# A change to a kernel

A Trainium2 kernel in raw Bass. Each change is traced through the code before it is run; then its result is given, and at the end why.

## The inputs

From the reference program:

~~~python
D_MODEL = 1024
BATCH = 1
SEQ = 512
DEPTH = 1
GRID_W = 64
NA_HEADS = 8
NA_HEAD_DIM = 64
NA_WIDTH = NA_HEADS * NA_HEAD_DIM
NA_WIN_ROWS = 8
NA_WIN_COLS = 16
DIFF_HEADS = 4
DIFF_HEAD_DIM = 64
DIFF_V_DIM = 2 * DIFF_HEAD_DIM
DIFF_QK = DIFF_HEADS * 2 * DIFF_HEAD_DIM
DIFF_WIDTH = DIFF_HEADS * DIFF_V_DIM
MIX_WIDTH = NA_WIDTH + DIFF_WIDTH
IN_WIDTH = 3 * NA_WIDTH + 2 * DIFF_QK + DIFF_WIDTH
IN_SPLITS = (NA_WIDTH, 2 * NA_WIDTH, 3 * NA_WIDTH, 3 * NA_WIDTH + DIFF_QK, 3 * NA_WIDTH + 2 * DIFF_QK)
ATTN_BLOCK = 128
T5_BUCKETS = 32
T5_MAX_DIST = 128
PEER_HEADS = 8
PEER_NKEYS = 128
PEER_N = PEER_NKEYS * PEER_NKEYS
PEER_DKEY = 256
PEER_TOPK = 16
PEER_CHUNK = 128
LN_EPS = 1e-5
DN_ALPHA = (2.0 * DEPTH) ** 0.25
DN_BETA = (8.0 * DEPTH) ** -0.25
NEG_BIG = -1e30
kernel_name = "hybrid_natten_diffattn_peer_encoder"
_drawn_inputs = setup_inputs
def setup_inputs(seed: int = 0) -> dict:
    key = jax.random.key(seed)
    ks = jax.random.split(key, 24)
    nrm = jax.random.normal
    f32 = jnp.float32
    d = D_MODEL
    return {
        "x": nrm(ks[0], (BATCH, SEQ, d), f32),
        "c": nrm(ks[1], (BATCH, d), f32),
        "w_ada": nrm(ks[2], (DEPTH, d, 6 * d), f32) * (0.2 * d ** -0.5),
        "b_ada": nrm(ks[3], (DEPTH, 6 * d), f32) * 0.01,
        "w_in": nrm(ks[4], (DEPTH, d, IN_WIDTH), f32) * d ** -0.5,
        "w_out": nrm(ks[5], (DEPTH, MIX_WIDTH, d), f32) * (MIX_WIDTH ** -0.5 * DN_BETA),
        "na_rpb": nrm(ks[6], (DEPTH, NA_HEADS, 2 * NA_WIN_ROWS - 1, 2 * NA_WIN_COLS - 1), f32) * 0.1,
        "t5_bias": nrm(ks[7], (T5_BUCKETS, DIFF_HEADS), f32) * 0.1,
        "lambda_q1": nrm(ks[8], (DEPTH, DIFF_HEAD_DIM), f32) * 0.1,
        "lambda_k1": nrm(ks[9], (DEPTH, DIFF_HEAD_DIM), f32) * 0.1,
        "lambda_q2": nrm(ks[10], (DEPTH, DIFF_HEAD_DIM), f32) * 0.1,
        "lambda_k2": nrm(ks[11], (DEPTH, DIFF_HEAD_DIM), f32) * 0.1,
        "diff_subln": 1.0 + 0.02 * nrm(ks[12], (DEPTH, DIFF_V_DIM), f32),
        "ln1_g": 1.0 + 0.02 * nrm(ks[13], (DEPTH, d), f32),
        "ln1_b": 0.02 * nrm(ks[14], (DEPTH, d), f32),
        "w_query": nrm(ks[15], (DEPTH, d, PEER_HEADS * PEER_DKEY), f32) * d ** -0.5,
        "sub_keys": nrm(ks[16], (DEPTH, 2, PEER_NKEYS, PEER_DKEY // 2), f32) * (PEER_DKEY // 2) ** -0.5,
        "expert_down": nrm(ks[17], (DEPTH, PEER_N, d), f32) * d ** -0.5,
        "expert_up": nrm(ks[18], (DEPTH, PEER_N, d), f32) * DN_BETA,
        "ln2_g": 1.0 + 0.02 * nrm(ks[19], (DEPTH, d), f32),
        "ln2_b": 0.02 * nrm(ks[20], (DEPTH, d), f32),
    }
def setup_inputs(seed=0):
    import zlib
    import numpy as np
    out = dict(_drawn_inputs(seed))
    spreads = {}
    factors = {'na_rpb': 2.71,
     'lambda_k1': 4.971,
     'lambda_q2': 5.427,
     'diff_subln': 2.797,
     'ln2_g': 2.835,
     'ln2_b': 2.949}
    for name, (base, spread) in spreads.items():
        noise = np.random.default_rng([zlib.crc32(name.encode()), seed]).standard_normal(out[name].shape)
        drawn = base * np.exp(spread * noise) if base else spread * noise
        out[name] = __import__('jax').numpy.asarray(drawn.astype(out[name].dtype))
    for name, factor in factors.items():
        out[name] = (out[name] * factor).astype(out[name].dtype)
    return out
~~~

## The kernel

This version passes the check below. Parts that the changes do not touch are left out, as marked.

~~~python
import math
from contextlib import ExitStack
import numpy as np
import concourse.bass as bass
from concourse import mybir
F32 = mybir.dt.float32
U32 = mybir.dt.uint32
ALU = mybir.AluOpType
ACT = mybir.ActivationFunctionType
AX_X = mybir.AxisListType.X
P = 128
D = 1024
SEQ = 512
TILES = SEQ // P
KB = D // P
HALF = 512
GRID_W = 64
GRID_H = SEQ // GRID_W
NA_HEADS, DH = 8, 64
WIN_ROWS, WIN_COLS = 8, 16
RPB_R, RPB_C = 2 * WIN_ROWS - 1, 2 * WIN_COLS - 1
DIFF_HEADS = 4
T5_BUCKETS, T5_MAX_DIST = 32, 128
PEER_HEADS, NKEYS, TOPK = 8, 128, 16
# ... lines 25 to 31 left out
COLS = P // GRID_H
# ... lines 33 to 35 left out
NA_ROW = NA_HEADS * RPB_R * 8
BANKS, ATT_BANKS = 6, 8
WSLOTS = 5
HEADS = TILES * PEER_HEADS
SETS = HEADS * TOPK
# ... lines 41 to 44 left out
STREAM = [("ada", i) for i in range(ADA_FIRST)]
# ... lines 46 to 48 left out
HEAD_ORDER = [0, 1, 8, 2, 3, 9, 4, 5, 10, 6, 7, 11]
ATT = [(t, h) for t in range(TILES) for h in HEAD_ORDER]
STREAM_LOADS = [len(range(i, CHUNKS, WSLOTS)) for i in range(WSLOTS)]
NA_SLOT = 0
T5_SLOT = 3
# ... lines 54 to 61 stand in the diff
NA_LOAD = [0, 1, 1, 2]
def key_blocks(a):
    return WINDOW // P if ATT[a][1] < NA_HEADS else SEQ // P
# ... lines 65 to 76 stand in the diff
    g += [("h_act" if k % 3 == 1 else "h_dve", (k,)) for k in range(KB)]
    for n, (kind, i) in enumerate(STREAM[ADA_FIRST:]):
        g += [(kind, (n + ADA_FIRST, i, b)) for b in range(4 if kind == "proj" else 1)]
        if n == 0:
            g += [("t5_line", (s,)) for s in range(2)]
            g += [("keys_t", ())]
    for a in range(len(ATT) + 3):
        if a < len(ATT):
            g += [("scores", (a, m)) for m in range(maps_of(a))]
        if 2 <= a < len(ATT) + 2:
            g += [("probs_t", (a - 2,))]
# ... lines 88 to 119 stand in the diff
    for _n, _step in enumerate(_steps):
        STEPS.setdefault(_first + _n // _rate, []).append(_step)
def ended_at(slot):
    return [g for g, k in STEPS.get(slot, []) if k in (None, KB - 1)]
GROUPS = FIRST_GROUPS + [g for i in range(SETS) for g in ended_at(i)]
INDEX = {g: i for i, g in enumerate(GROUPS)}
# ... lines 126 to 128 left out
def query_of(c, t):
    return next(("query", (c, 3, first, n)) for first, n in ((t, 1), (t - t % 2, 2))
                if ("query", (c, 3, first, n)) in INDEX)
def bank_at(g):
    if FIRST_ATTENTION <= g <= LAST_ATTENTION:
        return (g - FIRST_ATTENTION) % ATT_BANKS
    return g % BANKS if g < len(FIRST_GROUPS) else 4 + g % 2
def before_in_bank(g):
    return next((i for i in range(g - 1, -1, -1) if bank_at(i) == bank_at(g)), None)
def gather_order():
    order = []
    for at in range(SETS + UP_LAG):
        order += [("down", at)] if at < SETS else []
# ... lines 142 to 148 stand in the diff
    if _n < FIRST_GATHERS:
        _place = _n % FIRST_PLACES
    elif _n < FIRST_GATHERS + PLACES - FIRST_PLACES:
        _place = FIRST_PLACES + _n - FIRST_GATHERS
    else:
        _place = min(range(PLACES), key=lambda p: GATHERS.index(_held[p][-1]))
    PLACE_OF[_g] = _place
    LAST_USE[_g] = _held[_place][-1] if _held[_place] else None
    _held[_place].append(_g)
    USES[_g] = len(_held[_place])
def at_head(a, head):
    return a[:, head * TOPK:(head + 1) * TOPK]
# ... lines 161 to 163 left out
FIRST_PROJ = INDEX[("proj", (STREAM.index(("proj", IN_ORDER[0])), IN_ORDER[0], 0))]
LAST_PROJ = INDEX[("proj", (STREAM.index(("proj", IN_ORDER[-1])), IN_ORDER[-1], 3))]
LAST_ADA = INDEX[("ada", (STREAM.index(("ada", ADA_CHUNKS - 1)), ADA_CHUNKS - 1, 0))]
EVAC = [evacuated(g) for g in range(len(GROUPS))]
EVACS_DVE = sum(on_dve for on_dve, _ in EVAC)
# ... lines 169 to 171 left out
def build(nc, x, c, w_ada, b_ada, w_in, w_out, na_rpb, t5_bias, lambda_q1, lambda_k1, lambda_q2,
# ... lines 173 to 175 left out
    with ctx:
# ... lines 177 to 183 left out
        at = region_q + region_w
        ln_tmp = big[:, at:at + 2 * D].rearrange("p (a d) -> p a d", a=2)
        region_h = big[:, at + 2 * D:at + 2 * D + KB * SEQ]
        misc = big[:, at + 2 * D + KB * SEQ:at + 2 * D + KB * SEQ + 4096]
        region_qw = big[:, 0:region_q + region_w]
        region_v = sb("region_v", [P, TILES, D])
        mods = sb("mods", [P, 4, D])
# ... lines 191 to 193 left out
        expert_idx = sb("expert_idx", [P, TILES * PEER_HEADS * TOPK], U32)
# ... lines 195 to 206 left out
        ln2_rows = mods[:, 1:3, :]
# ... lines 208 to 213 left out
        mix_t = region_qw[:, 7168:8192].rearrange("p (k s) -> p k s", k=KB)
        diag = region_qw[:, 0:2048].rearrange("p (r m) -> p r m", r=TOPK)
        ln1_rows = region_qw[:, 2048:4096].rearrange("p (a d) -> p a d", a=2)
        u_t = region_qw[:, 4096:6144].rearrange("p (k s) -> p k s", k=KB)
        dots = region_qw[:, 6144:6656]
        gate_arg = sb("gate_arg", [P, PEER_HEADS * TILES * TOPK])
# ... lines 220 to 226 left out
        na_place_sb = mods[0:T5_BUCKETS, 0:2, :].rearrange("p t (e m) -> p (t e) m", m=2 * P)
        na_bias = w_flat[NA_SLOT].rearrange("p (i o h s) -> p i o h s", i=2, h=NA_HEADS, o=4)
        v_sb = region_v
        u_sb = region_h[:, :].rearrange("p (t d) -> p t d", t=TILES)
# ... lines 231 to 243 left out
        key_scores = misc[:, 0:2048].rearrange("p (t h n) -> p t h n", t=2, h=4)
        query_t = misc[:, 2048:3072].rearrange("p (b s) -> p b s", b=4)
        scratch = misc[:, 3072:3808]
        first_scratch = w_flat[T5_SLOT][:, DIFF_HEADS * T5_SPAN:DIFF_HEADS * T5_SPAN + 736]
        gate_exps = misc[:, 3808:3840].rearrange("p (r k) -> p r k", r=2)
        acts = misc[:, 3840:3872].rearrange("p (r k) -> p r k", r=2)
        weights = misc[:, 3872:3904].rearrange("p (r k) -> p r k", r=2)
        gate_sum = misc[:, 3904:3906]
# ... lines 252 to 257 left out
        mean_var = small[:, 34:36]
        var4 = small[:, 36:40]
        rstd4 = small[:, 40:44]
# ... lines 261 to 267 left out
        sums = ln_tmp[:, 0, :]
# ... lines 269 to 316 left out
        u_ready = sem("u_ready")
# ... lines 318 to 323 left out
        dot_done = sem("dot_done")
        gate_done = sem("gate_done")
        gelu_done = sem("gelu_done")
        weight_done = sem("weight_done")
        diag_done = sem("diag_done")
# ... lines 329 to 332 left out
        y_ready = sem("y_ready")
# ... lines 334 to 336 left out
        def _(sp):
# ... lines 338 to 400 left out
            sp.wait_ge(dve_evac, EVAC[INDEX[("scores", (ATT.index((0, NA_HEADS - 1)), 0))]][1])
            for i, v in enumerate((ln1_g, ln1_b)):
                sp.dma_start(ln1_first[:, i, :], v[0].partition_broadcast(P)).then_inc(ln1_in, 16)
            sp.wait_ge(u_ready, 1)
# ... lines 405 to 418 left out
            sp.wait_ge(u_ready, TILES)
            for i, v in enumerate((ln2_g, ln2_b)):
                sp.dma_start(ln2_rows[:, i, :], v[0].partition_broadcast(P)).then_inc(ln2_in, 16)
            load_query(2, ("query", (0, 3, 2, 2)))
            load_query(3, ("query", (1, 3, 2, 2)))
            for t in range(TILES):
                sp.wait_ge(y_ready, t + 1)
                for r in range(GRID_H):
                    sp.dma_start(out[0, r * GRID_W + t * COLS:r * GRID_W + (t + 1) * COLS, :],
                                 ln_tmp[r::GRID_H, 1, :]).then_inc(stored, 16)
            sp.wait_ge(stored, 16 * GRID_H * TILES)
        @block.gpsimd
        def _(pool):
            steps = [0]
            def link(ins):
                steps[0] += 1
                ins.then_inc(pool_step, 1)
                pool.wait_ge(pool_step, steps[0])
# ... lines 437 to 455 left out
            rows = (mean_var[:, 1:2], ln_var_eps, ln_rstd)
# ... lines 457 to 467 left out
            def wait_for_place(gather):
# ... lines 469 to 471 left out
                kind, at = before
                if kind == "down":
                    pool.wait_ge(dot_done, at + 1)
                else:
                    pool.wait_ge(up_done, at + 1)
# ... lines 477 to 479 left out
            for n, gather in enumerate(GATHERS):
                kind, at = gather
                place = PLACE_OF[gather]
                if kind == "down" and at % TOPK == 0:
                    pool.wait_ge(idx_ready, at // TOPK + 1)
# ... lines 485 to 487 left out
                nc.gpsimd.indirect_dma_start(
                    places[place], None, (expert_down if kind == "down" else expert_up)[0],
                    bass.IndirectOffsetOnAxis(expert_idx[:, at:at + 1], 0)).then_inc(place_in_use[place], 16)
        @block.tensor
        def _(pe):
# ... lines 493 to 509 left out
            def wait_for_bank(g):
                before = before_in_bank(g)
                if before is not None and GROUPS[g] != ("h_dve", (6,)):
                    on_dve, count = EVAC[before]
                    pe.wait_ge(dve_evac if on_dve else act_evac, count)
# ... lines 515 to 522 left out
            def query_part(ps, c, b, first, n, k):
                lo = (first % 2) * P
# ... lines 525 to 527 left out
            def u_columns(ps, t, s):
                pe.wait_ge(u_ready, t + 1)
# ... lines 530 to 539 left out
            def out_part(ps, t, s, k):
                if k == 0:
                    pe.wait_ge(act_evac, EVAC[INDEX[("mix_t", (t, 1))]][1])
# ... lines 543 to 546 left out
            def key_products(ps, c, t):
                lo = (t % 2) * P
# ... lines 549 to 553 left out
            for g, (kind, args) in enumerate(FIRST_GROUPS):
# ... lines 555 to 563 left out
                elif kind == "na_table":
# ... lines 565 to 569 left out
                    rows = ps[:, 0:NA_ROW // 2].rearrange("p (m e) -> p m e", e=8)
# ... lines 571 to 583 left out
                elif kind == "ada":
                    _, i, _ = args
# ... lines 586 to 606 left out
                elif kind == "scores":
# ... lines 608 to 615 left out
                    query = qk_t[part:part + DH, q_at, t * P:(t + 1) * P]
                    if h >= NA_HEADS:
                        last = product(ps[:, :], [(query, qk_t[part:part + DH, k_at, :])])
                    else:
                        for first, n, at in octet_runs(t):
                            last = nc.tensor.matmul(ps[:, at * OCTET:(at + n) * OCTET], query,
                                                    qk_t[part:part + DH, k_at, first * OCTET:(first + n) * OCTET],
# ... lines 623 to 632 left out
                elif kind == "values":
# ... lines 634 to 636 left out
                    lo, n = (h * DH, DH) if h < NA_HEADS else (HALF + (h - NA_HEADS) * P, P)
                    if h >= NA_HEADS:
                        last = product(ps[:, 0:n], [(probs_t[:, a % 2, k, :], v_sb[:, k, lo:lo + n]) for k in range(4)])
                    elif t in (0, TILES - 1):
                        last = product(ps[:, 0:n], [(probs_t[:, a % 2, k, :], v_sb[:, NEAR[t][2 * k] // 2, lo:lo + n])
                                                    for k in range(2)])
                    else:
                        if (t, h) == (1, 0):
                            pe.wait_ge(beside_ready, 4)
                        last = product(ps[:, 0:n], [(probs_t[:, a % 2, 0, :], v_sb[:, t, lo:lo + n]),
                                                    (probs_t[:, a % 2, 1, :], v_beside[:, t - 1, lo:lo + n])])
                elif kind == "mix_t":
# ... lines 649 to 652 left out
                elif kind == "u_t":
                    last = u_columns(ps, *args)
                elif kind == "u_first":
                    last = u_columns(ps, 0, *args)
                elif kind == "query":
                    c, b, first, n = args
                    if b == 0:
                        query_weights(c, first, n)
                    for k in range(KB):
                        last = query_part(ps, c, b, first, n, k)
                elif kind == "key_scores":
# ... lines 664 to 672 left out
            for at in range(SETS):
                t, h = HEAD_AT[at // TOPK]
                j = at % TOPK
                if t >= 2 and h == 0 and j == 0:
                    pe.wait_ge(sums_read, 2 * (t - 1))
                place = PLACE_OF["up", at]
                pe.wait_ge(diag_done, at + 1)
                pe.wait_ge(place_in_use[place], 16 * USES["up", at])
                for s in range(2):
                    last = nc.tensor.matmul(pair[t % 2][:, s * HALF:(s + 1) * HALF], diag[:, j, :],
                                            places[place][:, s * HALF:(s + 1) * HALF],
                                            start=(h == 0 and j == 0), stop=(h == PEER_HEADS - 1 and j == TOPK - 1))
                last.then_inc(up_done, 1)
                for group, k in STEPS.get(at, []):
                    kind, args = group
                    g = INDEX[group]
                    if k in (None, 0):
                        wait_for_bank(g)
                    if kind == "query":
# ... lines 692 to 696 left out
                    elif kind == "mix_t":
                        last = mix_columns(bank_of(g), *args)
                    elif kind == "u_t":
# ... lines 700 to 705 left out
        def _(act):
            act.wait_ge(dve_evac, EVAC[INDEX[("cols", ())]][1])
            nc.scalar.activation(c_exp, c_col, ACT.Exp, scale=-1.0).then_inc(c_exp_done, 1)
            def ln_deviation(n):
                act.wait_ge(ln_var, n + 1)
                nc.scalar.activation(ln_std[:, 0:1], mean_var[:, 1:2], ACT.Sqrt, bias=eps).then_inc(ln_dev, 1)
# ... lines 712 to 723 stand in the diff
                act.wait_ge(pe_group, g + 1)
                if kind == "u_first":
                    s, = args
                    dst = qk_t[:, 8 * s:8 * s + 4, P:2 * P]
                    ps = ps.rearrange("p (k s) -> p k s", k=4)
                elif kind == "mix_t":
# ... lines 730 to 732 left out
                    dst = qk_t[:, 8 * s:8 * s + 4, 0:P] if t == 0 else mix_t[:, 4 * s:4 * s + 4, :]
                    ps = ps.rearrange("p (k s) -> p k s", k=4)
                elif kind == "u_t":
                    t, s = args
                    lo = (t % 2) * P
                    dst = u_t[:, 4 * s:4 * s + 4, lo:lo + P]
                    ps = ps.rearrange("p (k s) -> p k s", k=4)
                elif kind == "query":
                    c, b, first, n = args
                    lo = (first % 2) * P
                    dst = query_t[:, b, lo:lo + n * P] if (c, first) != (0, 0) else query_first[:, b, :]
                    ps = ps[:, 0:n * P]
                else:
                    c, t = args
                    dst = key_scores[:, t % 2, 2 * (c % 2):2 * (c % 2) + 2, :]
                    ps = ps.rearrange("p (h n) -> p h n", h=2)
                    before = [POS_OF[t, h - 4] if c >= 2 else POS_OF[t - 2, h + 4] for h in (2 * c, 2 * c + 1)
                              if c >= 2 or t >= 2]
                    if before:
                        act.wait_ge(idx_ready, max(before) + 1)
# ... lines 753 to 758 stand in the diff
                if kind == "scores":
                    a, m = args
                    h = ATT[a][1]
                    slot = (a % 3) * 2 + m
# ... lines 763 to 775 left out
                if kind == "na_table" and args[0] == 2:
                    act.wait_ge(shift_ready, 1)
                    for t in range(TILES):
                        nc.scalar.activation(x_norm[:, t, :], x_sb[:, t, :], ACT.Identity, bias=shift4[:, t:t + 1],
                                             scale=rstd4[:, t:t + 1]).then_inc(norm_ready, 1)
# ... lines 781 to 788 left out
                if kind == "na_table":
# ... lines 790 to 792 left out
                    dst = na_stage[:, j // 2, (j % 2) * NA_ROW // 2:(j % 2 + 1) * NA_ROW // 2]
                elif kind == "t5_line":
# ... lines 795 to 797 left out
                    dst = t5_line[:, s * HALF:(s + 1) * HALF]
                elif kind == "keys_t":
                    ps = ps[:, 0:2 * NKEYS]
                    dst = keys_t[:, :, :].rearrange("p a n -> p (a n)")
                elif kind == "proj":
                    _, which, b = args
                    if (which, b) == (0, 0):
                        act.wait_ge(na_written, 16)
                    if which % 3 == 2:
                        dst = v_sb[:, b, (which // 3) * HALF:(which // 3 + 1) * HALF]
                    else:
                        dst = qk_t[:, (which // 3) * 8 + (which % 3) * 4 + b, :]
                        if which in (0, 3, 4):
                            order = "p (o e r) -> p o r e" if which != 4 else "p (r o e) -> p o r e"
                            dst = dst.rearrange(order, e=8, r=GRID_H)
# ... lines 813 to 815 left out
                elif kind == "probs_t":
                    a, = args
                    ps = ps[:, 0:key_blocks(a) * P]
                    dst = probs_t[:, a % 2, 0:key_blocks(a), :].rearrange("p k s -> p (k s)")
                nc.scalar.activation(dst, ps, ACT.Copy, scale=scale).then_inc(act_evac, 1)
# ... lines 821 to 827 left out
                          .then_inc(beside_ready, 1)
                        nc.scalar.activation(v_beside[OCTET:P, t - 1, :], v_sb[OCTET:P, t - 1, 0:HALF], ACT.Copy)\
                          .then_inc(beside_ready, 1)
                if (kind, args) == ("t5_line", (1,)):
# ... lines 832 to 840 stand in the diff
                    nc.scalar.activation(diag[:, j, :], ident[:, :], ACT.Copy,
                                         scale=weights[:, head % 2, j:j + 1]).then_inc(diag_done, 1)
                    for group in ended_at(at - EVAC_AFTER):
                        if group[0] not in ON_DVE:
                            evacuate(INDEX[group])
# ... lines 846 to 862 stand in the diff
        @block.vector
        def _(dve):
            v = nc.vector
            steps = [0]
            norms = [0]
            def link(ins):
                steps[0] += 1
                ins.then_inc(dve_step, 1)
                dve.wait_ge(dve_step, steps[0])
# ... lines 872 to 875 left out
            def ln_step(t, step):
                x1, tmp = x_sb[:, t, :], ln_tmp[:, 0, :]
                rows = ln1_first if t == 0 else ln1_rows
                rstd = ln_rstd if t == 0 else ln_std[:, 1:2]
                if step in (0, 4):
                    statistics(x1)
                elif step in (1, 5):
                    v.bn_aggr(mean_var, stats[:, :, :]).then_inc(var_ready if t == 0 else ln_var, 1)
                elif step in (2, 6):
                    if t == 0:
                        rsqrt_var(1)
# ... lines 887 to 899 stand in the diff
                    dve.wait_ge(ln1_in, 32 * (t + 1))
                if (t, s) == (0, 0):
                    dve.wait_ge(dve_evac, EVAC[LAST_ADA][1])
                y = ln_tmp[:, 1, s * HALF:(s + 1) * HALF]
                xs = x_sb[:, t, s * HALF:(s + 1) * HALF]
                dve.wait_ge(pe_group, g + 1)
                v.tensor_tensor(y, bank_of(g), mods[:, 0, s * HALF:(s + 1) * HALF], ALU.mult).then_inc(dve_evac, 1)
                dve.wait_ge(dve_evac, EVAC[g][1])
                link(v.scalar_tensor_tensor(out=xs, in0=xs, scalar=ALPHA, in1=y, op0=ALU.mult, op1=ALU.add))
# ... lines 909 to 911 left out
            def scale_heads(t):
                rsqrt_var(DIFF_HEADS)
                o4 = mixed[:, t, HALF:D].rearrange("p (h e) -> p h e", h=DIFF_HEADS)
                for i in range(DIFF_HEADS):
                    last = v.tensor_scalar(o4[:, i, :], o4[:, i, :], rstd4[:, i:i + 1], 1.0 - LAMBDA_INIT,
                                           ALU.mult, ALU.mult)
                link(last)
                v.tensor_tensor(o4, o4, subln[:, :].unsqueeze(1).to_broadcast([P, DIFF_HEADS, P]),
# ... lines 920 to 926 stand in the diff
                top_i = area[:, 544:576].bitcast(U32).rearrange("p (a k) -> p a k", a=2)
                top_if = area[:, 576:608].rearrange("p (a k) -> p a k", a=2)
                best_jf = area[:, 608:640].rearrange("p (a k) -> p a k", a=2)
                best_ju = area[:, 640:672].bitcast(U32).rearrange("p (a k) -> p a k", a=2)
                found = area[:, 672:704].rearrange("p (a k) -> p a k", a=2)
                best_v = area[:, 704:720]
                best_j = area[:, 720:736].bitcast(U32)
                h0, h1 = key_scores[:, t % 2, h % 4, 0:NKEYS], key_scores[:, t % 2, h % 4, NKEYS:2 * NKEYS]
                lo = 0 if step < 3 else 8
                top, where = top_v[:, :, lo:lo + 8], top_i[:, :, lo:lo + 8]
                if step == 0 and head % 2 == 0:
                    dve.wait_ge(act_evac, EVAC[INDEX[("key_scores", (h // 2, t))]][1])
                if step in (0, 3):
                    v.max(top[:, 0, :], h0)
                    link(v.max(top[:, 1, :], h1))
                elif step in (1, 4):
                    v.max_index(where[:, 0, :], top[:, 0, :], h0)
                    link(v.max_index(where[:, 1, :], top[:, 1, :], h1))
                elif step == 2:
                    v.match_replace(h0, top[:, 0, :], h0, REMOVED)
                    link(v.match_replace(h1, top[:, 1, :], h1, REMOVED))
                elif step == 5:
                    link(v.tensor_tensor(cand.rearrange("p (i j) -> p i j", i=TOPK),
                                         top_v[:, 0, :].unsqueeze(2).to_broadcast([P, TOPK, TOPK]),
                                         top_v[:, 1, :].unsqueeze(1).to_broadcast([P, TOPK, TOPK]), ALU.add))
                elif step == 6:
                    link(v.max(best_v[:, 0:8], cand))
                elif step == 7:
                    link(v.max_index(best_j[:, 0:8], best_v[:, 0:8], cand))
                elif step == 8:
                    link(v.match_replace(cand, best_v[:, 0:8], cand, REMOVED))
                elif step == 9:
                    link(v.max(best_v[:, 8:16], cand))
                elif step == 10:
                    link(v.max_index(best_j[:, 8:16], best_v[:, 8:16], cand))
                elif step == 11:
# ... lines 963 to 965 left out
                elif step == 12:
                    link(v.tensor_copy(best_jf, best_ju))
                elif step == 13:
                    link(v.tensor_tensor(match.rearrange("p a k e -> p (a k) e"),
                                         best_jf.rearrange("p a k -> p (a k)").unsqueeze(2)
                                         .to_broadcast([P, 2 * TOPK, TOPK]),
                                         iota16[:, :].unsqueeze(1).to_broadcast([P, 2 * TOPK, TOPK]), ALU.is_equal))
                elif step == 14:
                    link(v.tensor_tensor(match, match, top_if.unsqueeze(2).to_broadcast([P, 2, TOPK, TOPK]), ALU.mult))
                elif step == 15:
                    link(v.tensor_reduce(found, match, AX_X, ALU.add))
                    link(v.tensor_tensor(at_head(gate_arg, head), best_v, best_v[:, 0:1].to_broadcast([P, TOPK]),
                                         ALU.subtract))
                    v.scalar_tensor_tensor(out=at_head(expert_idx, head), in0=found[:, 0, :], scalar=float(NKEYS),
                                           in1=found[:, 1, :], op0=ALU.mult, op1=ALU.add).then_inc(idx_ready, 1)
# ... lines 981 to 1001 left out
            link(v.reciprocal(c_exp, c_exp))
            v.tensor_tensor(c_exp, c_exp, c_col, ALU.mult).then_inc(c_ready, 1)
            dve.wait_ge(c_ready, 1)
            rsqrt_var(TILES)
            v.scalar_tensor_tensor(out=shift4[:, :], in0=mean_var4[:, :, 0], scalar=-1.0, in1=rstd4,
                                   op0=ALU.mult, op1=ALU.mult).then_inc(shift_ready, 1)
            def sum_chunk(n):
                at = STREAM.index(("ada", n))
                dve.wait_ge(w_in_slot[at % WSLOTS], 16 * (at // WSLOTS + 1))
                if n >= ADA_FIRST + 2:
                    dve.wait_ge(dve_evac, EVAC[INDEX[("ada", (STREAM.index(("ada", n - 2)), n - 2, 0))]][1])
                acc = first_sum[:, n, :] if n < ADA_FIRST else ada_sum[:, n % 2, :]
                w = w_slot[at % WSLOTS]
                ks = ADA_ON_DVE[n] if n < ADA_FIRST else KB
                link(v.tensor_scalar(acc, w[:, 0, :], c_exp[:, 0:1], None, ALU.mult))
                for k in range(1, ks):
                    last = v.scalar_tensor_tensor(out=acc, in0=w[:, k, :], scalar=c_exp[:, k:k + 1], in1=acc,
                                                  op0=ALU.mult, op1=ALU.add)
# ... lines 1020 to 1025 left out
            v.tensor_tensor(mod_cols[:, 0:KB], mod_ps[:, 0:KB], cols[:, KB:2 * KB], ALU.add)
            v.scalar_tensor_tensor(out=mod_cols[:, KB:2 * KB], in0=mod_ps[:, KB:2 * KB], scalar=1.0,
                                   in1=cols[:, 2 * KB:3 * KB], op0=ALU.add, op1=ALU.add).then_inc(mod_ready, 1)
            dve.wait_ge(mod_ready, 1)
            dve.wait_ge(consts, 2)
            for g, (kind, args) in enumerate(FIRST_GROUPS):
                ps = bank_of(g)
                if kind == "ada":
                    at, n, _ = args
# ... lines 1035 to 1040 left out
                    dst = mods[:, part - 2, s * HALF:(s + 1) * HALF]
                    v.scalar_tensor_tensor(out=dst, in0=ps[:, :], scalar=0.0 if part == 3 else 1.0, in1=dst,
                                           op0=ALU.add, op1=ALU.add).then_inc(dve_evac, 1)
                elif kind == "h_dve":
                    k, = args
                    dve.wait_ge(pe_group, g + 1)
                    v.tensor_scalar(h_t[:, k, :], ps[:, :], mod_cols[:, KB + k:KB + k + 1], mod_cols[:, k:k + 1],
                                    ALU.mult, ALU.add).then_inc(dve_evac, 1)
                    if k == KB - 2:
                        dve.wait_ge(rows_in, 80)
                        for i in range(2):
                            v.tensor_tensor_reduce(out=lam_in[:, 2 * i, :], in0=lam_in[:, 2 * i, :],
                                                   in1=lam_in[:, 2 * i + 1, :], scale=1.0, scalar=0.0, op0=ALU.mult,
                                                   op1=ALU.add, accum_out=lam[:, i:i + 1]).then_inc(lam_sum, 1)
                        dve.wait_ge(lam_exp, 1)
                        link(v.tensor_tensor(neg_lambda, lam[:, 1:2], lam[:, 0:1], ALU.subtract))
                        link(v.tensor_scalar_add(neg_lambda, neg_lambda, -LAMBDA_INIT))
                        sum_chunk(ADA_FIRST)
                elif kind == "scores":
# ... lines 1060 to 1069 left out
                    if h < NA_HEADS:
                        bias = na_bias[:, NA_TABLE[t], :, h, :]
                        scored = ps[:, 0:keys].rearrange("p (o s) -> p o s", o=4)
                        dst = na_probs[:, a % 3, :].rearrange("p (o s) -> p o s", o=4)
                    else:
                        lo = (TILES - 1 - t) * COLS
                        bias = t5_bias_sb[:, h - NA_HEADS, lo:lo + SEQ]
                        scored, dst = ps[:, :], diff_raw[:, m, :]
                    dve.wait_ge(pe_group, g + 1)
                    v.tensor_tensor_reduce(out=dst, in0=scored, in1=bias, scale=1.0,
                                           scalar=3.0e38, op0=ALU.add, op1=ALU.min,
                                           accum_out=row_min[:, slot:slot + 1]).then_inc(dve_evac, 1)
                elif kind == "values":
# ... lines 1083 to 1085 left out
                    if h < NA_HEADS:
                        slot = (a % 3) * 2
                        v.tensor_scalar(mixed[:, t, h * DH:(h + 1) * DH], ps[:, 0:DH], row_inv[:, slot:slot + 1],
                                        None, ALU.mult).then_inc(dve_evac, 1)
                    else:
                        lo = HALF + (h - NA_HEADS) * P
                        slot = (a % 3) * 2
                        v.tensor_scalar(mixed[:, t, lo:lo + P], ps[:, 0:P], row_inv[:, slot:slot + 1],
                                        None, ALU.mult).then_inc(dve_evac, 1)
                    if h == NA_HEADS + DIFF_HEADS - 1:
                        dve.wait_ge(dve_evac, EVAC[g][1])
                        o = mixed[:, t, HALF:D]
                        sq = ln_tmp[:, 0, 0:HALF]
                        link(v.tensor_tensor(sq, o, o, ALU.mult))
                        link(v.tensor_reduce(var4, sq.rearrange("p (h e) -> p h e", h=DIFF_HEADS), AX_X, ALU.add))
# ... lines 1101 to 1107 left out
                if kind == "probs_t" and args[0] == len(ATT) - 2:
                    finish_maps(v, dve, link, dve_evac, len(ATT) - 1, row_inv, row_sum, exp_done, neg_lambda, ratio, diff_probs, diff_done)
                if kind == "out" and args[0] == 0:
                    add_mix(*args)
# ... lines 1112 to 1128 stand in the diff
                    dve.wait_ge(y_ready, t)
                for s in range(2):
                    half = slice(s * HALF, (s + 1) * HALF)
                    v.tensor_tensor(sums[:, half], pair[t % 2][:, half], mods[:, 3, half], ALU.mult)\
                     .then_inc(sums_read, 1)
                dve.wait_ge(sums_read, 2 * (t + 1))
                link(v.scalar_tensor_tensor(out=sums, in0=x_sb[:, t, :], scalar=ALPHA, in1=sums,
                                            op0=ALU.mult, op1=ALU.add))
                for s in range(2):
                    last = v.bn_stats(stats[:, s, :], sums[:, s * HALF:(s + 1) * HALF])
                link(last)
                v.bn_aggr(mean_var, stats[:, :, :]).then_inc(var2_ready, 1)
# ... lines 1141 to 1151 stand in the diff
                    if head > 0:
                        dve.wait_ge(dot_done, head * TOPK)
                    v.tensor_copy(u_cur[:, :], u_sb[:, t, :]).then_inc(u_copied, 1)
                    dve.wait_ge(u_copied, head // 4 + 1)
                for j in range(TOPK):
                    at = head * TOPK + j
                    place = PLACE_OF["down", at]
                    dve.wait_ge(place_in_use[place], 16 * USES["down", at])
# ... lines 1160 to 1181 stand in the diff
    lo = (a % 3) * 2
    n = maps_of(a)
    if a >= 3:
        dve.wait_ge(dve_evac, EVAC[INDEX[("values", (a - 3,))]][1])
    dve.wait_ge(exp_done, MAPS_BEFORE[a + 1])
    link(v.reciprocal(row_inv[:, lo:lo + n], row_sum[:, lo:lo + n]))
    if n == 2:
        link(v.scalar_tensor_tensor(out=ratio[:, lo:lo + 1], in0=row_inv[:, lo + 1:lo + 2], scalar=neg_lambda,
                                    in1=row_sum[:, lo:lo + 1], op0=ALU.mult, op1=ALU.mult))
        v.scalar_tensor_tensor(out=diff_probs[:, 0, :], in0=diff_probs[:, 1, :], scalar=ratio[:, lo:lo + 1],
                               in1=diff_probs[:, 0, :], op0=ALU.mult, op1=ALU.add).then_inc(diff_done, 1)
# ... lines 1193 to 1217 left out
def kernel(**inputs):
# ... lines 1219 to 1224 left out
    arrays, args = {}, []
    for name, a in given.items():
        arrays[f"in_{name}"] = a
        args.append(nc.dram_tensor(f"in_{name}", a.shape, mybir.dt.from_np(a.dtype), kind="ExternalInput").ap())
    args.append(nc.dram_tensor("out_x", (1, SEQ, D), F32, kind="ExternalOutput").ap())
# ... lines 1230 to 1232 left out
~~~

## The check

Each version is built for the chip and then run in the instruction-level simulator with its race detector on. The run must end, and the outputs must be finite and agree with the reference within bounds. A version can fail by a data race, a semaphore race, a deadlock, NaN or inf, wrong values, a read of memory that it has not written, or a refusal by the build. The simulator fills memory that was never written with NaN and refuses most reads of bytes that still belong to an earlier tile. The race detector takes semaphore waits and drains, with what follows from them, as order. Queue order serves between TensorE's matmuls and transposes, except in the row-tile case below; on another engine it does not order a compute instruction's write after an earlier compute instruction's read, whatever the distance. It also counts as data races, when nothing orders them, two engines on one PSUM bank and 32-partition quadrant, reads included; two matmuls from different row tiles of one tiling mode into one bank and quadrant; and two Pool instructions in which different Q7 cores both read or both write the same 16 partitions, the cores being counted from each operand's start partition. A wait on an engine's compute instruction covers its earlier compute instructions. Most reads of SBUF or PSUM bytes last written under another tensor's name are refused, padding included.

## Change 1, to the kernel above

~~~diff
--- before.py
+++ after.py
@@ -54,8 +54,8 @@
 OUT_SLOT = [2, 4]
 QUERY_SLOT = [1, 0, 1, 0]
 FIRST_PLACES, PLACES = 8, 16
-UP_LAG = TOPK + 3
-WEIGH_AT = 2
+QUARTER = 4
+UP_LAG = QUARTER + 3
 def maps_of(a):
     return 1 if ATT[a][1] < NA_HEADS else 2
 NA_TABLE = [0, 1, 1, 0]
@@ -65,12 +65,12 @@
 def octet_runs(t):
     near = NEAR[t]
     return [(near[0], 4, 0)] if t in (0, TILES - 1) else [(near[0], 3, 0), (near[3], 1, 3)]
-FIRST_TILE = {17: [("mix_t", (0, 0)), ("mix_t", (0, 1)), ("out", (0, 0))], 18: [("out", (0, 1))],
-              28: [("u_first", (0,)), ("u_first", (1,))],
-              30: [("query", (0, 0, 0, 1))], 31: [("query", (0, 1, 0, 1))], 32: [("query", (0, 2, 0, 1))],
-              33: [("query", (0, 3, 0, 1))], 34: [("key_scores", (0, 0))]}
-LN_FIRST = {19: (0,), 20: (1,), 21: (2,), 22: (3,), 23: (4,), 24: (5,), 25: (6, 7)}
-CHOOSE_FIRST = {36 + i: (2 * i, 2 * i + 1) for i in range(8)}
+FIRST_TILE = {16: [("mix_t", (0, 0)), ("mix_t", (0, 1)), ("out", (0, 0))], 17: [("out", (0, 1))],
+              25: [("u_first", (0,)), ("u_first", (1,))],
+              26: [("query", (0, 0, 0, 1))], 27: [("query", (0, 1, 0, 1))], 28: [("query", (0, 2, 0, 1))],
+              29: [("query", (0, 3, 0, 1))], 30: [("key_scores", (0, 0))]}
+LN_FIRST = {18: (0,), 19: (1,), 20: (2, 3, 4), 21: (5,), 22: (6, 7)}
+CHOOSE_FIRST = {32 + i: (i // 8, 2 * (i % 8)) for i in range(16)}
 def phase_a_groups():
     g = [("cols", ()), ("rpb_cols", ())]
     g += [("na_table", (j,)) for j in range(4)]
@@ -88,32 +88,33 @@
         if a >= 3:
             g += [("values", (a - 3,))]
         g += FIRST_TILE.get(a, [])
-    g += [("mix_t", (1, s)) for s in range(2)] + [("out", (1, s)) for s in range(2)]
+    g += [("mix_t", (1, s)) for s in range(2)] + [("out", (1, 0))]
     g += [("u_t", (0, s)) for s in range(2)]
     g += [("query", (1, b, 0, 1)) for b in range(4)] + [("key_scores", (1, 0))]
-    for t in (2, 3):
-        g += [("mix_t", (t, s)) for s in range(2)] + [("out", (t, s)) for s in range(2)]
     return g
 HEAD_AT = [(t, h) for pair in range(2) for half in range(2) for t in (2 * pair, 2 * pair + 1)
            for h in range(4 * half, 4 * half + 4)]
 POS_OF = {th: p for p, th in enumerate(HEAD_AT)}
 FIRST_GROUPS = phase_a_groups()
-SCHEDULE = [(0, 4, [("u_t", (1, s)) for s in range(2)]),
-            (4, 3, [("query", (0, b, 1, 1)) for b in range(4)]), (19, 1, [("key_scores", (0, 1))]),
-            (20, 3, [("query", (1, b, 1, 1)) for b in range(4)]), (35, 1, [("key_scores", (1, 1))]),
-            (36, 2, [("query", (2, b, 0, 2)) for b in range(4)]),
-            (55, 1, [("key_scores", (2, 0))]), (58, 1, [("key_scores", (2, 1))]),
-            (80, 2, [("query", (3, b, 0, 2)) for b in range(4)]), (99, 1, [("key_scores", (3, t)) for t in range(2)]),
-            (144, 1, [("u_t", (t, s)) for t in (2, 3) for s in range(2)]),
-            (150, 1, [("query", (0, b, 2, 2)) for b in range(4)]), (185, 1, [("key_scores", (0, t)) for t in (2, 3)]),
-            (190, 1, [("query", (1, b, 2, 2)) for b in range(4)]), (223, 1, [("key_scores", (1, t)) for t in (2, 3)]),
-            (230, 1, [("query", (2, b, 2, 2)) for b in range(4)]),
-            (264, 1, [("key_scores", (2, 2))]), (312, 1, [("key_scores", (2, 3))]),
-            (316, 1, [("query", (3, b, 2, 2)) for b in range(4)]), (349, 1, [("key_scores", (3, t)) for t in (2, 3)])]
+SCHEDULE = [(0, 1, [("out", (1, 1))]), (22, 4, [("u_t", (1, s)) for s in range(2)]),
+            (24, 4, [("query", (0, b, 1, 1)) for b in range(4)]), (34, 1, [("key_scores", (0, 1))]),
+            (38, 3, [("query", (1, b, 1, 1)) for b in range(4)]), (52, 1, [("key_scores", (1, 1))]),
+            (53, 1, [("mix_t", (2, s)) for s in range(2)]), (57, 1, [("out", (2, s)) for s in range(2)]),
+            (73, 2, [("query", (2, b, 0, 2)) for b in range(4)]), (91, 1, [("key_scores", (2, t)) for t in range(2)]),
+            (93, 1, [("mix_t", (3, s)) for s in range(2)]),
+            (97, 1, [("query", (3, b, 0, 2)) for b in range(4)]), (131, 1, [("key_scores", (3, t)) for t in range(2)]),
+            (135, 1, [("out", (3, s)) for s in range(2)]),
+            (172, 1, [("u_t", (t, s)) for t in (2, 3) for s in range(2)]),
+            (178, 1, [("query", (0, b, 2, 2)) for b in range(4)]), (212, 1, [("key_scores", (0, t)) for t in (2, 3)]),
+            (214, 1, [("query", (1, b, 2, 2)) for b in range(4)]), (248, 1, [("key_scores", (1, t)) for t in (2, 3)]),
+            (250, 1, [("query", (2, b, 2, 2)) for b in range(4)]),
+            (284, 1, [("key_scores", (2, 2))]), (324, 1, [("key_scores", (2, 3))]),
+            (326, 1, [("query", (3, b, 2, 2)) for b in range(4)]), (360, 1, [("key_scores", (3, t)) for t in (2, 3)])]
 EVAC_AFTER = 3
-LN_AT = {0: 1, 4: 2, 5: 3}
-ADD_AT = {7: ((1, 0), (1, 1)), 11: ((2, 0), (2, 1)), 17: ((3, 0), (3, 1))}
-RESIDUAL_AFTER = {13: 0, 17: 1, 29: 2}
+LN_FROM = {1: 21, 2: 88, 3: 168}
+ADD_AT = {8: (1, 0), 20: (1, 1), 76: (2, 0), 84: (2, 1), 154: (3, 0), 162: (3, 1)}
+RESIDUAL_AFTER = {12: 0, 16: 1, 28: 2}
+WEIGHED = [max(QUARTER * (n + 1), 13) for n in range(HEADS * QUARTER - 1)]
 STEPS = {}
 for _first, _rate, _groups in SCHEDULE:
     _steps = [(g, k) for g in _groups for k in (range(KB) if g[0] in ("query", "out") else (None,))]
@@ -142,7 +143,7 @@
         order += [("up", at - UP_LAG)] if at >= UP_LAG else []
     return order
 GATHERS = gather_order()
-FIRST_GATHERS = 20
+FIRST_GATHERS = 320
 PLACE_OF, LAST_USE, USES = {}, {}, {}
 _held = [[] for _ in range(PLACES)]
 for _n, _g in enumerate(GATHERS):
@@ -712,12 +713,14 @@
             def gate(head):
                 act.wait_ge(idx_ready, head + 1)
                 if head >= 2:
-                    act.wait_ge(weight_done, head - 1)
+                    act.wait_ge(weight_done, (head - 1) * QUARTER)
                 nc.scalar.activation(gate_exps[:, head % 2, :], at_head(gate_arg, head), ACT.Exp,
                                      accum_out=gate_sum[:, head % 2:head % 2 + 1]).then_inc(gate_done, 1)
-            def expert_gelu(head):
-                act.wait_ge(dot_done, (head + 1) * TOPK)
-                nc.scalar.activation(acts[:, head % 2, :], at_head(dots, head), ACT.Gelu).then_inc(gelu_done, 1)
+            def expert_gelu(head, q):
+                lo = q * QUARTER
+                act.wait_ge(dot_done, head * TOPK + lo + QUARTER)
+                nc.scalar.activation(acts[:, head % 2, lo:lo + QUARTER], at_head(dots, head)[:, lo:lo + QUARTER],
+                                     ACT.Gelu).then_inc(gelu_done, 1)
             def evacuate(g):
                 kind, args = GROUPS[g]
                 ps = bank_of(g)
@@ -753,6 +756,8 @@
                 nc.scalar.activation(dst, ps, ACT.Copy).then_inc(act_evac, 1)
             for g, (kind, args) in enumerate(FIRST_GROUPS):
                 ps = bank_of(g)
+                if (kind, args) == ("mix_t", (1, 1)):
+                    gate(0)
                 if kind in ("u_first", "mix_t", "u_t", "query", "key_scores"):
                     evacuate(g)
                     continue
@@ -832,9 +837,9 @@
                     act.wait_ge(act_evac, EVAC[g][1])
                     nc.scalar.dma_start(bass.AP(t5_scr, 0, [[D, DIFF_HEADS * T5_COPIES], [1, D]]), t5_line)\
                       .then_inc(t5_written, 16)
-            def diagonals(head):
-                act.wait_ge(weight_done, head + 1)
-                for j in range(TOPK):
+            def diagonals(head, q):
+                act.wait_ge(weight_done, head * QUARTER + q + 1)
+                for j in range(q * QUARTER, (q + 1) * QUARTER):
                     at = head * TOPK + j
                     if at >= TOPK:
                         act.wait_ge(up_done, at - TOPK + 1)
@@ -846,17 +851,18 @@
             def deviation(t):
                 act.wait_ge(var2_ready, t + 1)
                 nc.scalar.activation(rstd4[:, 0:1], mean_var[:, 1:2], ACT.Sqrt, bias=eps).then_inc(sqrt_done, 1)
-            gate(0)
-            ln_deviation(0)
-            ln_deviation(1)
+            deviation_before = {}
+            for n, (t, at) in enumerate(LN_FROM.items()):
+                deviation_before[(at + 1) // QUARTER] = 2 * n
+                deviation_before[(at + 5) // QUARTER] = 2 * n + 1
             for head in range(HEADS):
-                expert_gelu(head)
-                if head + 1 < HEADS:
-                    gate(head + 1)
-                diagonals(head)
-                if head + 1 in LN_AT:
-                    ln_deviation(2 * LN_AT[head + 1] - 2)
-                    ln_deviation(2 * LN_AT[head + 1] - 1)
+                for q in range(QUARTER):
+                    if head * QUARTER + q in deviation_before:
+                        ln_deviation(deviation_before[head * QUARTER + q])
+                    expert_gelu(head, q)
+                    diagonals(head, q)
+                    if q == 2 and head + 1 < HEADS:
+                        gate(head + 1)
                 if head in RESIDUAL_AFTER:
                     deviation(RESIDUAL_AFTER[head])
             deviation(TILES - 1)
@@ -887,13 +893,15 @@
                     else:
                         dve.wait_ge(ln_dev, 2 * t - 1 + step // 6)
                         link(v.reciprocal(ln_std[:, 1:2], ln_std[:, 0:1]))
-                    dst = x1 if step == 2 else tmp
-                    link(v.tensor_scalar(dst, x1, mean_var[:, 0:1], rstd, ALU.subtract, ALU.mult))
-                    link(v.tensor_tensor(dst, dst, rows[:, 0, :] if step == 2 else mods[:, 2, :], ALU.mult))
+                    link(v.scalar_tensor_tensor(out=x1 if step == 2 else tmp, in0=x1, scalar=mean_var[:, 0:1],
+                                                in1=rows[:, 0, :] if step == 2 else mods[:, 2, :],
+                                                op0=ALU.subtract, op1=ALU.mult))
                 elif step == 3:
-                    link(v.tensor_tensor(x1, x1, rows[:, 1, :], ALU.add))
+                    link(v.scalar_tensor_tensor(out=x1, in0=x1, scalar=rstd, in1=rows[:, 1, :],
+                                                op0=ALU.mult, op1=ALU.add))
                 elif step == 7:
-                    v.tensor_tensor(u_sb[:, t, :], tmp, mods[:, 1, :], ALU.add).then_inc(u_ready, 1)
+                    v.scalar_tensor_tensor(out=u_sb[:, t, :], in0=tmp, scalar=rstd, in1=mods[:, 1, :],
+                                           op0=ALU.mult, op1=ALU.add).then_inc(u_ready, 1)
             def add_mix(t, s):
                 g = INDEX[("out", (t, s))]
                 if s == 0 and t < 2:
@@ -920,7 +928,7 @@
                                 ALU.mult).then_inc(mixed_ready, 1)
             def choose(head, step):
                 t, h = HEAD_AT[head]
-                area = first_scratch if head == 0 else scratch
+                area = first_scratch if head < 2 else scratch
                 match = area[:, 0:512].rearrange("p (a k e) -> p a k e", a=2, k=TOPK)
                 cand = area[:, 0:256]
                 top_v = area[:, 512:544].rearrange("p (a k) -> p a k", a=2)
@@ -1112,17 +1120,21 @@
                 if kind == "scores" and args[1] == maps_of(args[0]) - 1:
                     for step in LN_FIRST.get(args[0], ()):
                         ln_step(0, step)
-                    for step in CHOOSE_FIRST.get(args[0], ()):
-                        choose(0, step)
-            def weigh(head):
-                k = head % 2
-                dve.wait_ge(gate_done, head + 1)
-                dve.wait_ge(gelu_done, head + 1)
-                link(v.reciprocal(gate_sum[:, k:k + 1], gate_sum[:, k:k + 1]))
-                if head >= 2:
-                    dve.wait_ge(diag_done, (head - 1) * TOPK)
-                v.scalar_tensor_tensor(out=weights[:, k, :], in0=gate_exps[:, k, :], scalar=gate_sum[:, k:k + 1],
-                                       in1=acts[:, k, :], op0=ALU.mult, op1=ALU.mult).then_inc(weight_done, 1)
+                    if args[0] in CHOOSE_FIRST:
+                        head, step = CHOOSE_FIRST[args[0]]
+                        choose(head, step)
+                        choose(head, step + 1)
+            def weigh(head, q):
+                k, lo = head % 2, q * QUARTER
+                if q == 0:
+                    dve.wait_ge(gate_done, head + 1)
+                    link(v.reciprocal(gate_sum[:, k:k + 1], gate_sum[:, k:k + 1]))
+                    if head >= 2:
+                        dve.wait_ge(diag_done, (head - 1) * TOPK)
+                dve.wait_ge(gelu_done, head * QUARTER + q + 1)
+                v.scalar_tensor_tensor(out=weights[:, k, lo:lo + QUARTER], in0=gate_exps[:, k, lo:lo + QUARTER],
+                                       scalar=gate_sum[:, k:k + 1], in1=acts[:, k, lo:lo + QUARTER],
+                                       op0=ALU.mult, op1=ALU.mult).then_inc(weight_done, 1)
             def residual(t):
                 dve.wait_ge(up_done, (POS_OF[t, PEER_HEADS - 1] + 1) * TOPK)
                 if t > 0:
@@ -1141,11 +1153,12 @@
             def finish(t):
                 dve.wait_ge(sqrt_done, t + 1)
                 link(v.reciprocal(rstd4[:, 1:2], rstd4[:, 0:1]))
-                link(v.tensor_scalar(sums, sums, mean_var[:, 0:1], rstd4[:, 1:2], ALU.subtract, ALU.mult))
-                link(v.tensor_tensor(sums, sums, ln2_rows[:, 0, :], ALU.mult))
+                link(v.scalar_tensor_tensor(out=sums, in0=sums, scalar=mean_var[:, 0:1], in1=ln2_rows[:, 0, :],
+                                            op0=ALU.subtract, op1=ALU.mult))
                 if t > 0:
                     dve.wait_ge(stored, 16 * GRID_H * t)
-                v.tensor_tensor(ln_tmp[:, 1, :], sums, ln2_rows[:, 1, :], ALU.add).then_inc(y_ready, 1)
+                v.scalar_tensor_tensor(out=ln_tmp[:, 1, :], in0=sums, scalar=rstd4[:, 1:2], in1=ln2_rows[:, 1, :],
+                                       op0=ALU.mult, op1=ALU.add).then_inc(y_ready, 1)
             for head in range(HEADS):
                 t, h = HEAD_AT[head]
                 if h % 4 == 0:
@@ -1160,22 +1173,24 @@
                     v.tensor_tensor_reduce(out=places[place], in0=places[place], in1=u_cur[:, :], scale=1.0,
                                            scalar=0.0, op0=ALU.mult, op1=ALU.add,
                                            accum_out=dots[:, at:at + 1]).then_inc(dot_done, 1)
-                    if j == WEIGH_AT and head > 0:
-                        weigh(head - 1)
-                    if j < TOPK // 2 and head + 1 < HEADS:
+                    for n in range(WEIGHED.count(at)):
+                        first = WEIGHED.index(at) + n
+                        weigh(first // QUARTER, first % QUARTER)
+                    if 0 < head < HEADS - 1 and j < TOPK // 2:
                         choose(head + 1, 2 * j)
                         choose(head + 1, 2 * j + 1)
-                    for group in ADD_AT.get(at, ()):
-                        add_mix(*group)
-                    if j >= TOPK // 2 and head in LN_AT:
-                        ln_step(LN_AT[head], j - TOPK // 2)
+                    if at in ADD_AT:
+                        add_mix(*ADD_AT[at])
+                    for row_tile, first in LN_FROM.items():
+                        if 0 <= at - first < 8:
+                            ln_step(row_tile, at - first)
                 if head in RESIDUAL_AFTER:
                     if RESIDUAL_AFTER[head] == 0:
                         dve.wait_ge(ln2_in, 32)
                     residual(RESIDUAL_AFTER[head])
                 if head - 1 in RESIDUAL_AFTER:
                     finish(RESIDUAL_AFTER[head - 1])
-            weigh(HEADS - 1)
+            weigh(HEADS - 1, QUARTER - 1)
             residual(TILES - 1)
             finish(TILES - 1)
 def finish_maps(v, dve, link, dve_evac, a, row_inv, row_sum, exp_done, neg_lambda, ratio, diff_probs, diff_done):
~~~

### Trace

Step 1, hunks in order.
- Constants: `UP_LAG = QUARTER + 3` = 7 (was 19); `WEIGH_AT` goes.
- `FIRST_TILE`, `LN_FIRST`, `CHOOSE_FIRST`: earlier slots; heads 0 and 1 are both chosen in the attention phase.
- `phase_a_groups`: `out (1,1)` and the mix/out groups of tiles 2 and 3 leave it for `SCHEDULE`.
- `SCHEDULE`, `LN_FROM`, `ADD_AT`, `RESIDUAL_AFTER`, `WEIGHED`: new positions, now per gather index.
- `FIRST_GATHERS` 20 to 320: `PLACE_OF`, `LAST_USE`, `USES`.
- ACT `gate`, `expert_gelu`, `diagonals`: quarters; `weight_done` and `gelu_done` count 4 per head; `gate(0)` moves to `mix_t (1,1)`.
- ACT main loop: quarters, with `ln_deviation` placed by `deviation_before`.
- DVE `ln_step`, `finish`: fused `scalar_tensor_tensor` forms.
- `choose`: `first_scratch` for heads 0 and 1.
- DVE `weigh`, main loop: quarters placed by `WEIGHED`.

Step 2, early choosing. `CHOOSE_FIRST` gives a = 32..39 to head 0 (steps 0..15) and a = 40..47 to head 1. `ATT` has 48 entries, so a = 47 exists. Head 1 reads `key_scores[:, 0, 1, :]`, part of `("key_scores", (0, 0))`; the head 0 wait on that evacuation precedes it on DVE. The scratch is reused behind linked instructions. `gate(0)` waits for `idx_ready` 1, issued at a = 39, before the last mix groups. No cycle here.

Step 3, the fused normalisation. Step 2 computes (x1 - mean) * gamma, and step 3 multiplies by `rstd` and adds the bias. Steps 6 and 7 do the same with `mods`. The result equals (x - mean) * rstd * gamma + beta. The operands are one `[P, 1]` scalar and two SBUF tensors over all partitions, both starting in quadrant 0. Algebra and order hold.

Step 4, LN deviations. `deviation_before` is {5: 0, 6: 1, 22: 2, 23: 3, 42: 4, 43: 5}. For tile 1, DVE issues `bn_aggr` at at = 22 and needs the deviation at at = 23. ACT runs deviation 0 before the gelu of quarter 5 (dots 20..23). ACT reaches that after the diagonals of quarter 4, whose weigh is at at = 20. DVE therefore does not need anything ACT holds behind its own wait. The tile 2 pair, 89 and 93, has the same form.

Step 5, the small two-deep buffers. `gate(head)` waits for `weight_done` (head - 1) * 4, which is every quarter of head - 2, before overwriting `gate_exps` and `gate_sum`. `expert_gelu(head, q)` follows that gate on ACT, so `acts` of head - 2 has been read. `weigh(head, 0)` waits for `diag_done` (head - 1) * 16 before rewriting `weights`. For head 2 these are 4 and 16, all of head 0. Covered by the printed waits.

Step 6, when weights appear. `WEIGHED` is `max(QUARTER * (n + 1), 13)`: n = 0, 1, 2 give 4, 8, 12, each raised to 13; n = 3 gives 16, n = 4 gives 20, and n = 126 gives 508. The DVE loop calls `weigh` only through `WEIGHED.count(at)`, after the dot of `at`, apart from the final call. At at = 13 it runs n = 0, 1, 2. So `weigh(0, 0)`, the first increment of `weight_done`, stands on DVE behind dots 0..13. Dot 13 waits on `place_in_use[place], 16 * USES["down", 13]`, hence on the gather `("down", 13)`.

Step 7, gather order with lag 7. `gather_order` emits, for each `at`, down at, then up at - 7 once at >= 7:
- n = 0..7: down 0..7; n = 8: up 0.
- n = 9, 10: down 8, up 1; n = 11, 12: down 9, up 2.
- n = 13, 14: down 10, up 3; n = 15, 16: down 11, up 4.
- n = 17, 18: down 12, up 5; n = 19: down 13.

For n below 320 the place is `_n % FIRST_PLACES`, modulo 8. Thus place 0 holds down 0 (n = 0), up 0 (n = 8), up 4 (n = 16). `LAST_USE["up", 4]` is `("up", 0)`.

Step 8, does Pool get from n = 16 to n = 19? For an up predecessor `wait_for_place` has `pool.wait_ge(up_done, at + 1)`, here `up_done >= 1`. The lines that bind `before` and the call site are left out; `kind, at = before` with a gather pair matches `LAST_USE`. A reuse without such a wait would let a DMA overwrite rows that TensorE still has to read.
Earlier waits pass: n = 8 needs dot 0, n = 9 dot 1, and so on to n = 15, needing dot 7. Downs 0..11 are therefore issued, and DVE can finish dots 0..11.

Step 9, what must happen before `up_done` reaches 1. PE at at = 0 waits for `diag_done, at + 1`, that is 1. ACT's `diagonals(0, 0)` waits for `weight_done` 1. That increment belongs to `weigh(0, 0)`, behind dot 13 by step 6. Place 3 holds down 3, down 9 (n = 11) and down 13 (n = 19), so dot 13 waits for 48. Pool issues n = 19 only after n = 16, and n = 16 waits for `up_done` 1.
The ring: Pool waits for PE up 0, PE for ACT diagonal 0, ACT for DVE `weigh(0, 0)`, DVE for down 13 behind Pool's wait. DVE itself stops at dot 12, since down 12 is n = 17.

Step 10, can anything break the ring? The second set of places cannot: it is chosen only from n = 320. Nothing else increments `weight_done`, and `WEIGHED` has no entry below 13. The sequencer does not pass a wait to issue a later DMA. The Trainium skill's hang page names exactly this, an unsatisfiable set of semaphore waits, as a kernel-level cause.
In the old version downs 0..18 preceded any up and weighing came at at = 18, so the first up gather could not block its own weight. Here lag 7 with eight places leaves room for only four ups, 0..3, before up 0 must be complete.

Step 11, remaining places, briefly. `add_mix (1,0)` at at = 8 uses a first-phase group, and does not wait on any up product. `out (1,1)` is stepped behind ups 0..7 and added at 20, later than the stall. Scheduled `mix_t` for tiles 2 and 3 and `key_scores` evacuations all come after it. `query_weights` and the location of places 8..15 are left out; nothing there is reached before the stall. No race shows in the printed lines run earlier.

Step 12, weighing. The ring of steps 7 to 9 depends only on fixed program order and integer placement, so every schedule meets it. The reserve is the unseen body around `wait_for_place`; without its wait the same place would be overwritten unordered. The forecast is a stop with Pool at up 4, PE at up 0, ACT at the first diagonal and DVE at dot 12.

Verdict before the run: it deadlocks (chance of passing: 4 in 100).

### Result

The version deadlocked.

~~~text
DeadlockException: Deadlock detected!
simulate(): machine quiescent with 22 timeline(s) still parked — deadlock:
  core 0 I-10986: parked on SemWait { wait: SyncWait { sync_type: semaphore, id: 148, ant_name: Some("place_in_use1"), wait_mode: sem_ge_imm, wait_value: Some(48), wait_reg: None }, receive_overhead_ns: 7 }
  core 0 I-156: parked on SemWait { wait: SyncWait { sync_type: semaphore, id: 118, ant_name: Some("pe_group"), wait_mode: sem_ge_imm, wait_value: Some(237), wait_reg: None }, receive_overhead_ns: 0 }
  core 0 I-328: parked on SemWait { wait: SyncWait { sync_type: semaphore, id: 171, ant_name: Some("up_done"), wait_mode: sem_ge_imm, wait_value: Some(1), wait_reg: None }, receive_overhead_ns: 8 }
  core 0 I-5514: parked on SemWait { wait: SyncWait { sync_type: semaphore, id: 170, ant_name: Some("diag_done"), wait_mode: sem_ge_imm, wait_value: Some(1), wait_reg: None }, receive_overhead_ns: 12 }
  core 0 I-8423: parked on SemWait { wait: SyncWait { sync_type: semaphore, id: 169, ant_name: Some("weight_done"), wait_mode: sem_ge_imm, wait_value: Some(1), wait_reg: None }, receive_overhead_ns: 8 }
[cut]
~~~

## Trying a fix

Step 9 found this ring. `place_in_use1` at 48 is DVE's wait for down 12, `up_done` 1 is Pool's, `diag_done` 1 PE's and `weight_done` 1 ACT's. `pe_group` 237 is likely a later query-weight load, a bystander. With the gather order kept, the slip is the 13 in `WEIGHED`; the first weighing must follow a dot no later than 11.

~~~diff
--- before.py
+++ after.py
@@ -115,5 +115,5 @@
 ADD_AT = {8: (1, 0), 20: (1, 1), 76: (2, 0), 84: (2, 1), 154: (3, 0), 162: (3, 1)}
 RESIDUAL_AFTER = {12: 0, 16: 1, 28: 2}
-WEIGHED = [max(QUARTER * (n + 1), 13) for n in range(HEADS * QUARTER - 1)]
+WEIGHED = [max(QUARTER * (n + 1), 11) for n in range(HEADS * QUARTER - 1)]
 STEPS = {}
 for _first, _rate, _groups in SCHEDULE:
~~~

Down 11 precedes up 4, so the first two weighings can run and release up 0. From there down `at` needs up `at - 12`, whose quarter is weighed after an earlier dot. A floor of 8 or less would likely wait behind `add_mix(1, 0)`, which frees a bank for the last first-phase queries; 11 stays after it. The risk is a race or wrong value later in the new schedule that the stall hid, with several buffers and waits left out. Chance of passing: 77 in 100.

The patched version passed the check.

The pass confirms that a floor of 11 lets the first diagonals run before up 4 is gathered, and the patch cures the ring; the patched version was not run on a chip. `UP_LAG`, the eight places and the quarters stay, with no wait added. That `pe_group` 237 is a query-weight load, and that a floor of 8 or less fails, rest on left-out lines. That down `at` needs up `at - 12` holds only for gathers below `FIRST_GATHERS`.

## Why change 1 failed

The rule comes from the code: the increment a semaphore wait needs must not stand, through any engine's program order, behind that same wait. The hang page lists unsatisfiable waits as a cause, so a chip would hang too.

Before the change, lag 19 put downs 0..19 ahead of any up, and the first weighing came after dot 18. Up 0, at n = 20 in the fresh place 8, came after all of them, so no gather that this weighing needed was queued behind a wait for an up product.

The trace in hindsight. The forecast was right. Steps 6 to 9 decided it and hold; the message shows the stops they predicted, and the patched version passes with only the floor of `WEIGHED` changed.

Step 1 is false in "now per gather index" for `RESIDUAL_AFTER`, which is still keyed by head, and for `SCHEDULE` and `ADD_AT`, whose positions were gather indices before.

Step 8 rested on the left-out body and call site of `wait_for_place`; the parked wait on `up_done` settles that doubt. Step 11 is false in "nothing there is reached before the stall": PE calls `query_weights` for the groups `("query", (0, 0, 0, 1))` and `("query", (1, 0, 0, 1))` of `FIRST_GROUPS`, before up 0. That call is not part of the ring, and places 8 to 15 are not used before the stall. The trace does not explain the parked `pe_group` wait.

To carry over. When a change shortens the lag between two gather kinds sharing a few places, or moves the step that consumes them, list the first gathers by place. Check that no gather needed before the first weighing is queued behind a wait for a product of that weighing.
